# A change to a kernel

A Trainium2 kernel in raw Bass. Each change is traced through the code before it is run; then its result is given, and at the end why.

## The inputs

From the reference program:

~~~python
D_MODEL = 1024
BATCH = 1
SEQ = 256
DEPTH = 1
ROPE_THETA = 500000.0
NORM_EPS = 1e-6
BLOCK_Q = 128
MLA_HEADS = 8
MLA_NOPE_DIM = 64
MLA_ROPE_DIM = 32
MLA_QK_DIM = MLA_NOPE_DIM + MLA_ROPE_DIM
MLA_V_DIM = 64
MLA_Q_RANK = 384
MLA_KV_RANK = 256
MLA_WIDTH = MLA_HEADS * MLA_V_DIM
DIFF_HEADS = 4
DIFF_HEAD_DIM = 64
DIFF_V_DIM = 2 * DIFF_HEAD_DIM
DIFF_ROT_DIM = DIFF_HEAD_DIM // 4
DIFF_QK_WIDTH = DIFF_HEADS * 2 * DIFF_HEAD_DIM
DIFF_WIDTH = DIFF_HEADS * DIFF_V_DIM
N_BRANCHES = 2
IN_SIZES = (MLA_Q_RANK, MLA_KV_RANK, MLA_ROPE_DIM, DIFF_QK_WIDTH, DIFF_QK_WIDTH, DIFF_WIDTH, N_BRANCHES * D_MODEL)
IN_WIDTH = MLA_Q_RANK + MLA_KV_RANK + MLA_ROPE_DIM + 2 * DIFF_QK_WIDTH + DIFF_WIDTH + N_BRANCHES * D_MODEL
FFN_HIDDEN = ((-(-8 * D_MODEL // 3) + 255) // 256) * 256
GRID_W = 64
CTX_LEN = 256
D_MIX = D_MODEL
D_POOL = D_MIX // 2
POOL_WINDOWS = (2, 4, 8, 16)
POOL_GW = D_POOL // len(POOL_WINDOWS)
D_ATTN = D_MIX - D_POOL
NA_HEADS = 8
NA_KH_MAX = 8
def setup_inputs(seed=0):
    out = dict(first_inputs(seed))
    for name, value in second_inputs(seed + 1).items():
        if name != "x":
            out[name + "_2"] = value
    return out
def setup_inputs(seed=0):
    import zlib
    import numpy as np
    out = dict(_drawn_inputs(seed))
    spreads = {}
    factors = {'norm_mix_g': 2.706,
     'b_gate': 2.768,
     'mla_q_norm_g': 8.0,
     'mla_kv_norm_g': 8.0,
     'diff_lambda_k1': 8.0,
     'diff_lambda_q2': 8.0,
     'diff_subln_g': 5.108,
     'norm_ffn_g': 3.403,
     'ada_b_2': 4.395,
     'norm1_g_2': 4.705,
     'pool_scale_2': 2.796,
     'na_rpb_2': 8.0,
     'norm2_g_2': 8.6}
    for name, (base, spread) in spreads.items():
        noise = np.random.default_rng([zlib.crc32(name.encode()), seed]).standard_normal(out[name].shape)
        drawn = base * np.exp(spread * noise) if base else spread * noise
        out[name] = jnp.asarray(drawn.astype(out[name].dtype))
    for name, factor in factors.items():
        out[name] = (out[name] * factor).astype(out[name].dtype)
    return out
~~~

## The kernel

This version passes the check below. Parts that the changes do not touch are left out, as marked.

~~~python
import math
import numpy as np
import concourse.bass as bass
from concourse import mybir
from concourse.alu_op_type import AluOpType as ALU
F32 = mybir.dt.float32
F32R = mybir.dt.float32r
U32 = mybir.dt.uint32
I32 = mybir.dt.int32
BF16 = mybir.dt.bfloat16
ACT = mybir.ActivationFunctionType
AXX = mybir.AxisListType.X
P = 128
# ... lines 14 to 30 left out
PE_H, NKEYS, TOPK = 8, 128, 16
# ... lines 32 to 40 left out
K_IDENT, K_ONES, K_IOTA, K_MASK, K_FREQ = 0, 128, 256, 384, 640
HALF_M, HALF_D = ROPE // 2, DIFF_ROT // 2
N_FREQ = HALF_M + HALF_D
N_CONST = K_FREQ + N_FREQ
RING_SLOTS = 5
BLOCK = 1024
SLOT = 2 * BLOCK
POOL_SHARE = dict(early=-4, early_G=2, ctx_in2=1, w_gate=2, w_up=2, down=2, wq=1)
AHEAD = 3
UNIT = 256
HID_BUFS = 3
ADA_FIRST_BUFS, ADA_BUFS = 3, 4
SELECT_ORDER = "HDHHDHHDHHDHEDEEDEEDEEDEEDEE"
EARLY_BESIDE_G = 21
CTX_UNIT = 8
G_WORDS = NKEYS * T
SBUF_BASE = 16512
OFF = dict(
    gates_T=0, dq=4096, dk=5120, dv=6144, lat=7168, qm=8512, kv=10048, km=12096, lat_hi=13632, lat_lo=14912,
    qm_T=16192, km_T=18240, dq_T=20288, dk_T=21312, o_mla=22336, o_diff=23360,
    xres=24384, xs=26432, score_bufs=26432, prob_T=28480, rope_tmp=29504, rope=30016, small=30304, posi=52288, turns=52296,
    oa_hi=7168, oa_lo=8192, ob_hi=9216, ob_lo=10240, merged=16192, merged_hi=12096, merged_lo=14144,
    c_rows=30688, ada_junk=(51520, 52344), gate_diag=4096, ada_bufs=(47104, 48128, 49152, 0, 1024, 2048, 3072),
# ... lines 64 to 70 stand in the diff
class Events:
    def __init__(self, sem, order=None):
        self.sem, self.count, self.fixed = sem, 0, order is not None
        self.number = {key: n + 1 for n, key in enumerate(order or ())}
    def at(self, *key):
        return self.sem, self.number[key]
    def inc(self, *key):
        self.count += 1
        if self.fixed:
            assert self.number[key] == self.count, (key, self.count)
        else:
            self.number[key] = self.count
        return self.sem, 1
class Waits:
    def __init__(self, eng):
        self.eng, self.passed = eng, {}
    def wait_ge(self, sem, value):
        if value > self.passed.get(id(sem), 0):
            self.eng.wait_ge(sem, value)
            self.passed[id(sem)] = value
# ... lines 91 to 104 left out
TG = 4
N_G = T // TG
# ... lines 107 to 120 left out
    def plain(key, src, kc, n, before=0):
# ... lines 122 to 162 left out
    for at in range(N_UNITS + V_LAG):
# ... lines 164 to 206 left out
def build(nc, a, out, parked_x, parked_g2, parked_units):
    from contextlib import ExitStack
    ctx = ExitStack()
    with ctx:
        sem = lambda name: ctx.enter_context(nc.semaphore(name))
        def place(name, words, dt=F32, offset=None):
            o = OFF[name] if offset is None else offset
            return nc.alloc_sbuf_tensor_at("sb_" + name, [P, words], dt, offset=SBUF_BASE + 4 * o)[:, :]
# ... lines 215 to 260 left out
        banks = [ctx.enter_context(nc.psum_tensor(f"bank{i}", [P, 512], F32)) for i in range(8)]
        bank_full = [sem(f"bank{b}_full") for b in range(8)]
        bank_free = [sem(f"bank{b}_free") for b in range(8)]
        use_of, n_used, idle_banks = {}, [0] * 8, list(range(8))
        def psum(*key):
            return banks[use_of[key][0]]
        def full(*key):
            b, n = use_of[key]
            return bank_full[b], n + 1
        def freed(*key):
            b, n = use_of[key]
            return bank_free[b], n + 1
        def fills(*key):
            return bank_full[use_of[key][0]], 1
        def gives(*key):
            return bank_free[use_of[key][0]], 1
        NORMS = ("x", "ffn", "ctx", "mix", "peer")
        SHIFTED = ("ctx", "mix", "peer")
        pairs_of = lambda names, n=NT: [(s, t) for s in names for t in range(n)]
        units = [("ffn", u) for u in range(N_FFN)] + [("peer", at) for at in range(N_UNITS)]
        att_items = [("causal", i) for i in range(32)] + [("na", i) for i in range(16)]
        squared = Events(sem("squared"))
        rms_done = Events(sem("rms_done"), pairs_of(("x",)) + [("lat", 0), ("lat", 1), ("lat", 2), ("lat", 3), ("od", 0)]
                          + pairs_of(("ffn", "ctx", "mid", "mix", "peer", "end")))
        mean_done = Events(sem("mean_done"))
        scaled = [Events(sem(f"scaled{t}"), pairs_of(NORMS, 2)) for t in range(NT)]
        chunk_lo = Events(sem("chunk_lo"), pairs_of(SHIFTED, 4))
        normed = Events(sem("normed"), pairs_of(("mid", "end")))
        hi_out = Events(sem("hi_out"))
# ... lines 290 to 296 stand in the diff
        rope_done = Events(sem("rope_done"), pairs_of(("kpe", "dq", "dk", "qm")))
        km_nope = Events(sem("km_nope"), [(t,) for t in range(NT)])
        km_pe = Events(sem("km_pe"), [(t,) for t in range(NT)])
        att_max, att_exp, att_inv = (Events(sem(n), att_items) for n in ("att_max", "att_exp", "att_inv"))
        od_mixed = Events(sem("od_mixed"), [(h, qb) for h in range(DIFF_H) for qb in range(NT)])
        od_scaled = Events(sem("od_scaled"), [(t, h) for t in range(NT) for h in range(DIFF_H)])
        gate_open = Events(sem("gate_open"))
        merged_sum, merged_lo = (Events(sem(n), [(j,) for j in range(4)]) for n in ("merged_sum", "merged_lo"))
        ada_done = Events(sem("ada_done"), ADA_STEPS)
        mod_done = Events(sem("mod_done"), [(n,) for n in ("csh1", "csc1", "sh1", "sc1", "sh2", "sc2")])
        hid_gated = Events(sem("hid_gated"), units[N_FFN:])
        hid_hi = Events(sem("hid_hi"))
        hid_lo = Events(sem("hid_lo"), units)
        x5_pool, x5_dve = (Events(sem(n), [(t,) for t in range(NT)]) for n in ("x5_pool", "x5_dve"))
        best_done = Events(sem("best_done"))
        cand_done = Events(sem("cand_done"), [(h,) for h in range(PE_H)])
        places_eq = Events(sem("places_eq"))
        places_done = Events(sem("places_done"), [(h,) for h in range(PE_H - 1)])
        picked = Events(sem("picked"), [(h,) for h in range(PE_H)] + [("weight",)])
        top_exp, top_sub = Events(sem("top_exp")), Events(sem("top_sub"), [()])
        hot_eq, hot_done = Events(sem("hot_eq"), [(q,) for q in range(N_G)]), Events(sem("hot_done"), [(q,) for q in range(N_G)])
        x6_pool = Events(sem("x6_pool"), [(t,) for t in range(NT)])
# ... lines 319 to 326 left out
        act_self, dve_self, pool_self = (Events(sem(f"{n}_self")) for n in ("act", "dve", "pool"))
# ... lines 328 to 341 left out
        iota = const[:, K_IOTA:K_IOTA + P]
# ... lines 343 to 401 left out
        g1row, g2row = place("g1row", D), place("g2row", D)
        ctx_T = pair("ctx", DC)
        zx, zc = token_buf("zx", 2048), token_buf("zc", 1024)
        band = place("band", 2048)
        bands = band.rearrange("p (k g t) -> p k g t", k=NT, g=4)
        pool_w = place("pool_w", 512)
        q_T, k_T, kc_T = (by_chunk(place(n, 1024)) for n in ("q_T", "k_T", "kc_T"))
        attn = token_buf("attn", 512)
        pooled_T = by_chunk(place("pooled_T", 1024))
        gated = place("gated", 1024)
        pq_T = by_chunk(place("pq_T", 4096))
        keys_T = place("keys_T", 2048)
        TW = 2 * NT
        s_all = place("s", 4096).rearrange("p (h g n) -> p h g n", h=PE_H, g=TW)
        s_work = place("s_work", 512).rearrange("p (g n) -> p g n", g=TW)
        v12 = place("v12", 512).rearrange("p (h t w k) -> p h t w k", h=PE_H, t=NT, w=2)
        i12 = place("i12", 512, U32).rearrange("p (h g k) -> p h g k", h=PE_H, g=TW)
        i12f = place("i12f", 512).rearrange("p (h g k) -> p h g k", h=PE_H, g=TW)
        cand = place("cand", 4096).rearrange("p (h t k) -> p h t k", h=PE_H, t=NT)
        cand_work = place("cand_work", 512).rearrange("p (t k) -> p t k", t=NT)
# ... lines 422 to 429 stand in the diff
        weight = place("weight", 256).rearrange("p (t h k) -> p t h k", t=NT, h=PE_H)
        best, total16, inv16 = (stat_col(NT * PE_H) for _ in range(3))
        iota16 = iota[:, 0:TOPK]
        early_buf = [place(f"early{i}", 512, F32, o) for i, o in enumerate(OFF["early"])]
        Gw = place("G", G_WORDS)
        Gv = by_chunk(Gw)
        pT = pick_T.rearrange("p (w t) -> p w t", w=3)
        hot = [place(f"hot{i}", 1024, F32, OFF["hid"] + 1024 * i).rearrange("p (w t n) -> p w t n", w=2, n=P) for i in range(HOT_BUFS)]
        end_i, end_g2_i, end_g_i = span["end_x",][0], span["end_g2",][0], span["end_g",][0]
        end_tmp = Gw[:, 2048:4096].rearrange("p (t d) -> p t d", t=NT)
        HEADS_1 = (("qm", qm, qm_T, [(h * MLA_QK, MLA_QK) for h in range(MLA_H)]),
                   ("km", km, km_T, [(h * MLA_QK, MLA_QK) for h in range(MLA_H)]),
                   ("dq", dq, dq_T, [(h * P, P) for h in range(DIFF_H)]),
                   ("dk", dk, dk_T, [(h * P, P) for h in range(DIFF_H)]))
        HEADS_2 = {"kc": (zc, 0, kc_T), "q": (zx, 512, q_T), "k": (zx, 1024, k_T)}
        causal = []
        for h in range(MLA_H):
            for qb in range(NT):
                causal.append(dict(q=qm_T[0:MLA_QK, h, qb * P:(qb + 1) * P], k=km_T[0:MLA_QK, h, 0:(qb + 1) * P], n=(qb + 1) * P, scale=MLA_QK ** -0.5,
                                   values=[kv[:, t, h * P:(h + 1) * P] for t in range(qb + 1)],
# ... lines 450 to 463 left out
        def tensor_program(e):
            pe = Waits(e)
            def take(*key):
                b = idle_banks.pop(0)
                use_of[key] = (b, n_used[b])
                n_used[b] += 1
                if n_used[b] > 1:
                    pe.wait_ge(bank_free[b], n_used[b] - 1)
                return banks[b]
            def give(*key):
                idle_banks.append(use_of[key][0])
            def norm_turns(stage):
                for c2 in range(DC // 2):
                    bank = take("norm", stage, c2)
# ... lines 478 to 484 left out
                    ins.then_inc(*fills("norm", stage, c2))
                    give("norm", stage, c2)
            def token_panel(key, x, ready):
                first_i, last_i = span[key][0], span[key][-1]
                n = plan[first_i].n
                opened = [take(key, t) for t in range(NT)]
                k0 = 0
                for i in span[key]:
# ... lines 493 to 500 left out
                    for t in range(NT):
                        for k in range(kb):
                            ins = e.matmul(opened[t][:, 0:n], x.hi[:, k0 + k, t * P:(t + 1) * P], lo[:, k, :], start=False, stop=i == last_i and k == kb - 1)
                        if i == last_i:
                            ins.then_inc(*fills(key, t))
# ... lines 506 to 510 left out
                for t in range(NT):
                    give(key, t)
            def feature_panel(key, x, ready):
                first_i, last_i = span[key][0], span[key][-1]
                bank = take(key)
# ... lines 516 to 534 left out
                ins.then_inc(*fills(key))
                release[last_i] = [full(key)]
                give(key)
            def whole(steps):
                for _ in steps:
                    pass
            def rows_onto(acc, key, unit, first, last):
                i0 = span[key][0]
                hid = hid_pair[unit[1] % HID_BUFS]
                for half_ in range(2):
# ... lines 545 to 554 left out
                    for t in range(NT):
                        for k in range(2):
                            ins = e.matmul(psum(acc, 2 * half_ + t)[:, :], hid.hi[:, k, t * P:(t + 1) * P], lo[:, k, :], start=False, stop=last and k == 1)
                        if last:
                            ins.then_inc(*fills(acc, 2 * half_ + t))
# ... lines 560 to 564 left out
            def head_turns(name, src, dst_blocks, *after):
                for i0 in range(0, len(dst_blocks), 2):
                    bank = take(name, i0)
# ... lines 568 to 572 left out
                    ins.then_inc(*fills(name, i0))
                    give(name, i0)
            norm_turns("x")
            xn = act_chunks("x")
            for j in range(2):
                whole(token_panel(("lat", j), act_T, xn))
            for j in range(3):
                whole(token_panel(("d", j), act_T, xn))
                if j == 1:
                    for c in range(5):
                        bank = take("latT", c)
# ... lines 584 to 586 left out
                        ins.then_inc(*fills("latT", c))
                        give("latT", c)
            lat_in = [freed("latT", c) for c in range(5)]
            for j in range(2):
                whole(token_panel(("uq", j), lat_T.part(0, 3), lat_in[0:3]))
            for j in range(2):
                whole(token_panel(("ukv", j), lat_T.part(3, 2), lat_in[3:5]))
            for j in range(2):
                whole(feature_panel(("gate", j), act_T, xn))
# ... lines 596 to 606 left out
            for what, i in CAUSAL_ORDER:
                it = causal[min(i, N_CAUSAL - 1)]
                kc = it["n"] // P
                if what == "scores":
                    bank = take("causal", "scores", i)
# ... lines 612 to 614 left out
                    e.matmul(bank[:, 0:it["n"]], it["q"], it["k"], start=True, stop=True).then_inc(*fills("causal", "scores", i))
                    give("causal", "scores", i)
                elif what == "turn":
                    bank = take("causal", "turn", i)
# ... lines 619 to 621 left out
                    ins.then_inc(*fills("causal", "turn", i))
                    give("causal", "turn", i)
                elif what == "values":
                    bank = take("causal", "values", i)
# ... lines 626 to 634 left out
                    ins.then_inc(*fills("causal", "values", i))
                    give("causal", "values", i)
# ... lines 637 to 639 left out
            for j in range(4):
                whole(feature_panel(("b_mla", j), oa_T, oa_in))
            head_turns("ob", o_diff, [(c * P, P) for c in range(4)], od_scaled.at(1, DIFF_H - 1))
            ob_in = [freed("ob", 0)] * 2 + [freed("ob", 2)] * 2
            for j in range(4):
                whole(feature_panel(("b_diff", j), ob_T, ob_in))
            for j in range(2):
                whole(token_panel(("w_out", j), merged_T, [merged_lo.at(c // 2) for c in range(DC)]))
            norm_turns("ffn")
            hn = act_chunks("ffn")
            for b in range(4):
                take("ffn_acc", b)
            def gate_row(name):
                for half_ in range(2):
                    bank = take(name, half_)
                    pe.wait_ge(*gate_diag.at(name))
                    e.matmul(bank[:, :], ones, diag[:, half_ * 512:(half_ + 1) * 512], start=True, stop=True).then_inc(*fills(name, half_))
                    give(name, half_)
            for u in range(N_FFN + 1):
                if u < N_FFN:
                    whole(feature_panel(("w_gate", u), act_T, hn))
                    if u == 4:
                        gate_row("g1")
                    whole(feature_panel(("w_up", u), act_T, hn))
# ... lines 664 to 667 left out
            for b in range(4):
                give("ffn_acc", b)
            hc = act_chunks("ctx")
            for j in (2, 3):
                whole(token_panel(("ctx_in2", j), ctx_T, hc))
# ... lines 673 to 676 left out
            for j in (1, 2, 3):
# ... lines 678 to 682 left out
                whole(steps)
                if j == 2:
                    head_turns("q", zx, [(512 + c, n) for c, n in blocks4], freed(("in2", 1), 0), freed(("in2", 1), 1))
            def pooled_group(g):
                bank = take("pool", g)
# ... lines 688 to 692 left out
                ins.then_inc(*fills("pool", g))
                give("pool", g)
                bank2 = take("pool_w", g)
                pe.wait_ge(pool_w_in, 16)
                pe.wait_ge(*freed("pool", g))
                e.matmul(bank2[:, 0:T], pool_w[:, g * P:(g + 1) * P], pooled_T[:, g, :], start=True, stop=True).then_inc(*fills("pool_w", g))
                give("pool_w", g)
# ... lines 700 to 710 left out
            for what, i in NA_ORDER:
                h, qb, lo = i // NT, i % NT, i // NT % 2 * 64
                if what == "scores":
                    q = q_T[lo:lo + 64, h // 2, qb * P:(qb + 1) * P]
                    for part, kk in enumerate((k_T, kc_T)):
                        bank = take("na", "scores", i, part)
# ... lines 717 to 719 left out
                        e.matmul(bank[:, 0:T], q, kk[lo:lo + 64, h // 2, :], start=True, stop=True).then_inc(*fills("na", "scores", i, part))
                    for part in range(2):
                        give("na", "scores", i, part)
                elif what == "turn":
                    bank = take("na", "turn", i)
# ... lines 725 to 727 left out
                    ins.then_inc(*fills("na", "turn", i))
                    give("na", "turn", i)
                elif what == "values":
                    bank = take("na", "values", i)
                    pe.wait_ge(*freed("na", "turn", i))
                    for t in range(NT):
                        pe.wait_ge(*freed(("in2", 3), t))
                        pe.wait_ge(*freed(("ctx_in2", 3), t))
                    o = h // 2 * P
                    vals = [zx[:, k, 1536 + o:1536 + o + P] for k in range(NT)] + [zc[:, k, 512 + o:512 + o + P] for k in range(NT)]
                    for k in range(4):
                        ins = e.matmul(bank[:, 0:P], pt_ring[i % 2][:, k * P:(k + 1) * P], vals[k], start=k == 0, stop=k == 3)
                    ins.then_inc(*fills("na", "values", i))
                    give("na", "values", i)
                elif what == "beside":
                    next(beside, None)
            head_turns("mixa", attn, blocks4, freed("na", "values", N_NA - 1))
            mix_in = [freed("pool_w", g) for g in range(4)] + [freed("mixa", 0)] * 2 + [freed("mixa", 2)] * 2
            for j in range(2):
# ... lines 747 to 752 stand in the diff
                pe.wait_ge(keys_in, 16)
                for t in range(NT):
                    for w in range(2):
                        o, c = (2 * t + w) * P, 2 * h + w
                        ins = e.matmul(bank[:, o:o + P], pq_T[:, c, t * P:(t + 1) * P], keys_T[:, c * P:(c + 1) * P], start=True, stop=True)
                ins.then_inc(*fills("s", h))
                give("s", h)
            n_h = n_e = 0
            for what in SELECT_ORDER:
                if what == "H":
                    panel = feature_panel(("wq", n_h), act_T, h2)
                    next(panel)
                    if n_h > 1:
                        key_scores(n_h - 1)
                    whole(panel)
                    if n_h == 0:
                        key_scores(0)
                    n_h += 1
                elif what == "E":
# ... lines 772 to 775 left out
                    whole(panel)
                    n_e += 1
            early_panel = None
            for what, n, b in expert_matrix_order():
                if what == "u":
                    if b == 0:
                        early_panel = feature_panel(("uT", n), act_T, h2)
                    next(early_panel, None)
                elif what == "picks":
                    for t in range(NT):
                        bank = take("picks", t)
                        pe.wait_ge(*picked.at(PE_H - 1))
                        pe.wait_ge(*picked.at("weight"))
                        for w, src in enumerate((pick[:, 2 * t], pick[:, 2 * t + 1], weight[:, t])):
                            ins = e.transpose(bank[:, w * P:(w + 1) * P], src.rearrange("p h k -> p (h k)"), ident)
                        ins.then_inc(*fills("picks", t))
                        give("picks", t)
                else:
                    bank, h = take("G", n), hot[n % HOT_BUFS]
                    pe.wait_ge(*hot_done.at(n))
                    for j in range(TG):
# ... lines 797 to 802 stand in the diff
                if at < N_UNITS and UNIT_ORDER[at] >= EARLY:
                    whole(feature_panel(("uT", UNIT_ORDER[at]), act_T, h2))
                if at >= V_LAG:
                    v = at - V_LAG
                    rows_onto("peer_acc", ("v", v), ("peer", v), v == 0, v == N_UNITS - 1)
        hid_used = {}
        def scalar_program(e):
            act = Waits(e)
            done_hi = [0]
            let_go = set()
            def hi_until(key, n=None):
                end = min(span[key][-1 if n is None else n] + AHEAD, len(plan) - 1)
                while done_hi[0] <= end:
                    i = done_hi[0]
                    if i >= R and not plan[i - R].split and i - R not in let_go:
                        break
                    done_hi[0] += 1
                    if plan[i].split:
                        act.wait_ge(*in_slot(i))
                        e.activation(flat_of(i, "hi"), flat_of(i, "raw"), ACT.Copy).then_inc(hi_done[i % R], 1)
# ... lines 823 to 836 left out
            def norm_out(stage, gain, shift=None, gain_ready=()):
                for c2 in range(DC // 2):
# ... lines 839 to 847 left out
                    else:
# ... lines 849 to 854 left out
                        ins.then_inc(*gives("norm", stage, c2))
            def copy_out(dst, src, *key):
                act.wait_ge(*full(*key))
                e.activation(dst, src, ACT.Copy).then_inc(*gives(*key))
# ... lines 859 to 921 left out
            for what, i in CAUSAL_ORDER:
# ... lines 923 to 931 left out
                elif what == "values":
# ... lines 933 to 942 left out
                    e.activation(dst, psum("causal", "values", i)[:, it["part"]], ACT.Copy, scale=inv_of[i % 4]).then_inc(*gives("causal", "values", i))
# ... lines 944 to 963 left out
            for u in range(N_FFN + 1):
                if u < N_FFN:
# ... lines 966 to 970 left out
                    e.activation(hid_raw[i], by_chunk(psum(("w_gate", u))[:, :]), ACT.Silu).then_inc(*gives(("w_gate", u)))
# ... lines 972 to 1023 left out
            for what, i in NA_ORDER:
                h, qb, lo = i // NT, i % NT, i // NT % 2 * 64
                buf = sb_ring[i % 4]
                if what == "scores":
# ... lines 1028 to 1030 left out
                    e.activation(buf[:, T:2 * T], psum("na", "scores", i, 1)[:, 0:T], ACT.Copy, scale=NA_SCALE).then_inc(*gives("na", "scores", i, 1))
# ... lines 1032 to 1040 left out
                elif what == "values":
                    act.wait_ge(*att_inv.at("na", i))
                    act.wait_ge(*full("na", "values", i))
                    e.activation(attn[:, qb, h * 64:(h + 1) * 64], psum("na", "values", i)[:, lo:lo + 64], ACT.Copy, scale=inv_of[i % 4]).then_inc(*gives("na", "values", i))
# ... lines 1045 to 1053 left out
            def early_out(u):
# ... lines 1055 to 1057 left out
                e.activation(by_chunk(early_buf[b]), by_chunk(psum(("uT", u))[:, :]), ACT.Gelu).then_inc(*gives(("uT", u)))
# ... lines 1059 to 1061 left out
            for what in SELECT_ORDER:
                if what == "H":
                    hi_until(("wq", n_h))
                    copy_out(pq_T[:, 2 * n_h:2 * n_h + 2, :], by_chunk(psum(("wq", n_h))[:, :]), ("wq", n_h))
                    copy_out(s_all[:, n_h], psum("s", n_h)[:, :].rearrange("p (g n) -> p g n", g=TW), "s", n_h)
# ... lines 1067 to 1071 left out
                else:
                    if n_d == PE_H:
                        act.wait_ge(*top_sub.at())
                        e.activation(topv, topv, ACT.Exp).then_inc(*top_exp.inc())
                    n_d += 1
            order = list(expert_matrix_order())
            for at in range(len(order) + G_LATER):
                if at < len(order) and order[at][0] == "u":
                    hi_until(("uT", order[at][1]), order[at][2])
                elif at < len(order) and order[at][0] == "G":
                    q = order[at][1]
                    act.wait_ge(*hot_eq.at(q))
                    for j in range(TG):
                        h = hot[q % HOT_BUFS][:, 1, j, :]
                        ins = e.activation(h, h, ACT.Copy, scale=pT[:, 2, q * TG + j:q * TG + j + 1])
                    ins.then_inc(*hot_done.inc(q))
                if at >= G_LATER:
                    what, n, b = order[at - G_LATER]
                    if what == "G":
# ... lines 1091 to 1096 left out
                        copy_out(Gv[:, :, n * TG:(n + 1) * TG], psum("G", n)[:, :].rearrange("p (t i) -> p i t", t=TG), "G", n)
                    elif b == 1:
                        early_out(n)
            for at in range(N_UNITS + V_LAG):
                if at < N_UNITS:
                    i, u = at % HID_BUFS, UNIT_ORDER[at]
                    if u >= EARLY:
# ... lines 1104 to 1107 left out
                        e.activation(hid_raw[i], by_chunk(psum(("uT", u))[:, :]), ACT.Gelu).then_inc(*gives(("uT", u)))
# ... lines 1109 to 1121 left out
        x6_dve = Events(sem("x6_dve"), [(t,) for t in range(NT)])
        def vector_program(e):
# ... lines 1124 to 1136 left out
            def own(ins):
                ins.then_inc(*dve_self.inc())
                dve.wait_ge(*dve_self.at())
# ... lines 1140 to 1149 left out
            def mod_columns(name):
# ... lines 1151 to 1153 left out
                if "sc" in name:
                    own(ins)
                    ins = e.scalar_tensor_tensor(mcol[name], mcol[name], 1.0, col("norm2_g" if name == "sc2" else "norm1_g", 0, DC), ALU.add, ALU.mult)
                if name in ("g1", "g2"):
                    own(ins)
# ... lines 1159 to 1168 left out
            def squares(stage, t, src, junk):
                own(e.tensor_tensor_reduce(junk, src, src, 1.0, 0.0, ALU.mult, ALU.add, rms[stage, t][0]))
# ... lines 1171 to 1182 left out
            def norm_lo(stage, gain=None, dst=None):
                dst = act_T if dst is None else dst
                for c2 in range(DC // 2):
                    if gain is not None:
# ... lines 1187 to 1190 left out
                        ins.then_inc(*gives("norm", stage, c2))
                    else:
# ... lines 1193 to 1195 left out
                        own(e.tensor_copy(to.hi, v))
                        e.tensor_tensor(to.lo, v, to.hi.bitcast(F32), ALU.subtract).then_inc(*chunk_lo.inc(stage, c2))
            def copy_out(dst, src, *key):
                dve.wait_ge(*full(*key))
                e.tensor_copy(dst, src).then_inc(*gives(*key))
# ... lines 1201 to 1204 left out
            def pair_lo(name, i0, dst):
                dve.wait_ge(*hi_out.at(name, i0))
                e.tensor_tensor(dst.lo, by_chunk(psum(name, i0)[:, :]), dst.hi.bitcast(F32), ALU.subtract).then_inc(*gives(name, i0))
# ... lines 1208 to 1220 left out
            own(e.tensor_copy(posf, posi))
            dve.wait_ge(const_in, 16)
            for t in range(NT):
                own(e.tensor_scalar(ang[:, t * N_FREQ:(t + 1) * N_FREQ], freq, posf[:, t:t + 1], None, ALU.mult))
# ... lines 1225 to 1228 left out
            own(e.tensor_scalar(turns, ang, 1.0 / two_pi, None, ALU.mult))
            own(e.tensor_copy(nturn, turns))
            own(e.scalar_tensor_tensor(red, nturn, -c1, ang, ALU.mult, ALU.add))
            for c in (c2, c3):
                own(e.scalar_tensor_tensor(red, nturn, -c, red, ALU.mult, ALU.add))
            def wrapped(v):
                own(e.tensor_scalar(tmp, v, math.pi, -two_pi, ALU.is_gt, ALU.mult))
                own(e.tensor_tensor(v, v, tmp, ALU.add))
                own(e.tensor_scalar(tmp, v, -math.pi, two_pi, ALU.is_lt, ALU.mult))
                own(e.tensor_tensor(v, v, tmp, ALU.add))
# ... lines 1239 to 1241 left out
            own(e.tensor_scalar(ang, red, math.pi / 2, None, ALU.add))
            wrapped(ang).then_inc(*angle.inc("cos"))
            dve.wait_ge(lam_in, 16)
            for i in range(2):
                ins = e.tensor_tensor_reduce(lam_junk, lam_rows[:, 2 * i * DIFF_D:(2 * i + 1) * DIFF_D], lam_rows[:, (2 * i + 1) * DIFF_D:(2 * i + 2) * DIFF_D],
                                             1.0, 0.0, ALU.mult, ALU.add, lam_s[:, i:i + 1])
                if i == 0:
                    own(ins)
            ins.then_inc(*lam_step.inc("dots"))
            dve.wait_ge(*lam_exp.at())
            own(e.tensor_scalar(lam_neg, lam_e[:, 1:2], -LAMBDA_INIT, None, ALU.add))
            e.tensor_tensor(lam_neg, lam_neg, lam_e[:, 0:1], ALU.subtract).then_inc(*lam_step.inc("minus"))
            take_ada("lat", 1)
            for j, dst in enumerate((dq, dk, dv)):
# ... lines 1256 to 1269 left out
                if j == 1:
                    for c in range(5):
                        dve.wait_ge(*hi_out.at("latT", c))
                        g = cols[:, COLS["q_norm_g"][0] + c:COLS["q_norm_g"][0] + c + 1]
                        e.scalar_tensor_tensor(lat_T.lo[:, c, :], psum("latT", c)[:, 0:T], g, lat_T.hi[:, c, :].bitcast(F32), ALU.mult, ALU.subtract).then_inc(*gives("latT", c))
# ... lines 1275 to 1314 left out
            for what, i in CAUSAL_ORDER:
                it = causal[min(i, N_CAUSAL - 1)]
                buf = sb_ring[i % 4][:, 0:it["n"]]
                if what == "scores":
                    dve.wait_ge(*(full("causal", "turn", i - 4) if i >= 4 else full("norm", "x", DC // 2 - 1)))
                    dve.wait_ge(*full("causal", "scores", i))
                    e.scalar_tensor_tensor(buf, psum("causal", "scores", i)[:, 0:it["n"]], it["scale"], mask[:, 2 * P - it["n"]:2 * P], ALU.mult, ALU.add).then_inc(*gives("causal", "scores", i))
# ... lines 1322 to 1338 left out
            for t in range(NT):
                for h in range(DIFF_H):
                    v = o_diff[:, t, h * P:(h + 1) * P]
                    dve.wait_ge(*od_mixed.at(h, t))
                    own(e.tensor_tensor_reduce(rope_tmp[:, 256:384], v, v, 1.0, 0.0, ALU.mult, ALU.add, tot[:, t * DIFF_H + h:t * DIFF_H + h + 1]))
            mean_of("od", 0, DIFF_V)
            dve.wait_ge(*rms_done.at("od", 0))
            own(e.tensor_scalar(r, r, 1.0 - LAMBDA_INIT, None, ALU.mult))
# ... lines 1347 to 1351 left out
            for j in range(4):
# ... lines 1353 to 1355 left out
                e.tensor_tensor(merged[:, 2 * j:2 * j + 2, :], by_chunk(psum(("b_mla", j))[:, :]), gates_T[:, 2 * j:2 * j + 2, :], ALU.mult).then_inc(*gives(("b_mla", j)))
# ... lines 1357 to 1359 left out
            for j in range(4):
# ... lines 1361 to 1364 left out
                e.tensor_tensor(gb, by_chunk(psum(("b_diff", j))[:, :]), gb, ALU.mult).then_inc(*gives(("b_diff", j)))
# ... lines 1366 to 1371 left out
            for j in range(2):
                lo_until(("w_out", j))
                for t in range(NT):
                    v = xr[:, t, 512 * j:512 * (j + 1)]
                    dve.wait_ge(*full(("w_out", j), t))
                    e.tensor_tensor(v, psum(("w_out", j), t)[:, :], v, ALU.add).then_inc(*gives(("w_out", j), t))
# ... lines 1378 to 1399 left out
            for u in range(N_FFN + 1):
                if u < N_FFN:
# ... lines 1402 to 1411 left out
                    e.tensor_tensor(hid_raw[i], by_chunk(psum(("w_up", u))[:, :]), hid_raw[i], ALU.mult).then_inc(*gives(("w_up", u)))
# ... lines 1413 to 1423 left out
            for half_ in range(2):
                for t in range(NT):
                    v = xr[:, t, half_ * 512:(half_ + 1) * 512]
                    dve.wait_ge(*full("ffn_acc", 2 * half_ + t))
                    e.tensor_tensor(v, psum("ffn_acc", 2 * half_ + t)[:, :], v, ALU.add).then_inc(*gives("ffn_acc", 2 * half_ + t))
# ... lines 1429 to 1438 left out
                    e.scalar_tensor_tensor(xv[:, t, :], xv[:, t, :], rms[stage, t][2], cut_of(gain_i, "full")[:, 0, :], ALU.mult, ALU.mult).then_inc(*normed.inc(stage, t))
# ... lines 1440 to 1465 left out
            def beside_na():
# ... lines 1467 to 1475 left out
                for g in range(4):
# ... lines 1477 to 1479 left out
                    e.scalar_tensor_tensor(act_T.lo[:, g, :], psum("pool_w", g)[:, 0:T], col("pool_scale", g), act_T.hi[:, g, :].bitcast(F32), ALU.mult, ALU.subtract).then_inc(*gives("pool_w", g))
# ... lines 1481 to 1485 left out
            for what, i in NA_ORDER:
                h, qb = i // NT, i % NT
                buf = sb_ring[i % 4]
                if what == "scores":
# ... lines 1490 to 1495 left out
                    e.scalar_tensor_tensor(buf[:, 0:T], psum("na", "scores", i, 0)[:, 0:T], NA_SCALE, cut_of(blk, "full")[:, 0, o:o + T], ALU.mult, ALU.add).then_inc(*gives("na", "scores", i, 0))
# ... lines 1497 to 1513 left out
            for j in range(2):
                lo_until(("w_out2", j))
                c = slice(512 * j, 512 * (j + 1))
                for t in range(NT):
# ... lines 1518 to 1522 left out
                    dve.wait_ge(*full(("w_out2", j), t))
                    e.tensor_tensor(g, psum(("w_out2", j), t)[:, :], g1row[:, c], ALU.mult).then_inc(*gives(("w_out2", j), t))
                    if j == 1:
                        dve.wait_ge(*freed(("w_out2", 1), t))
                        e.tensor_tensor(xr[:, t, c], g, xr[:, t, c], ALU.add).then_inc(*x5_dve.inc(t))
            norm_both("peer", xr, [x5_pool.at(1), x5_dve.at(1)], [full("na", "turn", N_NA - 1)])
            norm_lo("peer")
            def top16(rows):
                for x, _, vals, _ in rows:
                    ins = e.max(vals[:, 0:8], x)
                own(ins)
                for x, work, vals, _ in rows:
                    ins = e.match_replace(work, vals[:, 0:8], x, LOWEST)
                ins.then_inc(*dve_self.inc())
                for x, _, vals, idx in rows:
                    e.max_index(idx[:, 0:8], vals[:, 0:8], x)
                dve.wait_ge(*dve_self.at())
                for _, work, vals, _ in rows:
                    ins = e.max(vals[:, 8:16], work)
                own(ins)
# ... lines 1543 to 1553 stand in the diff
                own(top16([(cand[:, h, t, :], cand_work[:, t, :], topv[:, NT * h + t, :], topi[:, NT * h + t, :]) for t in range(NT)]))
                ti = topi[:, NT * h:NT * (h + 1), :]
                each = lambda c, n: c.unsqueeze(1).to_broadcast([P, n, TOPK])
                e.tensor_tensor(ab[:, h, :, 0, :], ti, each(four, NT), ALU.logical_shift_right)
                own(e.tensor_tensor(ab[:, h, :, 1, :], ti, each(fifteen, NT), ALU.bitwise_and))
                own(e.tensor_tensor(abf[:, h], ab[:, h].rearrange("p t w k -> p (t w) k"), each(nought, TW), ALU.add))
# ... lines 1560 to 1566 stand in the diff
            def sum_places(h):
                if h < PE_H - 1:
                    dve.wait_ge(*places_done.at(h))
                e.tensor_reduce(pick[:, :, h, :], eq[:, h % 2], AXX, ALU.add).then_inc(*picked.inc(h))
            dve.wait_ge(*x5_pool.at(1))
            n_h = n_d = n_e = 0
            for what in SELECT_ORDER:
                if what == "H":
                    lo_until(("wq", n_h))
                    n_h += 1
                elif what == "E":
                    lo_until(("uT", n_e))
                    n_e += 1
                else:
                    h = n_d
                    if h < PE_H:
                        best_keys(h)
                    if h >= 2:
                        sum_places(h - 2)
                    if h >= 1:
                        best_pairs(h - 1)
                        if h == PE_H:
                            own(e.tensor_copy(best, topv[:, :, 0]))
                            e.tensor_tensor(topv, topv, best.unsqueeze(2).to_broadcast([P, NT * PE_H, TOPK]), ALU.subtract).then_inc(*top_sub.inc())
                        match_places(h - 1)
                    n_d += 1
            sum_places(PE_H - 1)
            dve.wait_ge(*top_exp.at())
            own(e.tensor_reduce(total16, topv, AXX, ALU.add))
            own(e.reciprocal(inv16, total16))
            e.tensor_tensor(weight.rearrange("p t h k -> p h t k"), topv.rearrange("p (h t) k -> p h t k", t=NT),
                            inv16.rearrange("p (h t) -> p h t", t=NT).unsqueeze(3).to_broadcast([P, PE_H, NT, TOPK]), ALU.mult).then_inc(*picked.inc("weight"))
            for what, n, b in expert_matrix_order():
                if what == "u":
                    lo_until(("uT", n), b, 1)
                elif what == "picks":
                    for t in range(NT):
                        copy_out(pT[:, :, t * P:(t + 1) * P], psum("picks", t)[:, 0:3 * P].rearrange("p (w t) -> p w t", w=3), "picks", t)
                    for t in range(NT):
                        dve.wait_ge(*freed("picks", t))
                else:
                    h = hot[n % HOT_BUFS]
# ... lines 1609 to 1616 stand in the diff
                    i, u = at % HID_BUFS, UNIT_ORDER[at]
                    if u >= EARLY:
                        lo_until(("uT", u))
                        dve.wait_ge(*freed(("uT", u)))
                    else:
                        n_loaded[i] += 1
                        dve.wait_ge(hid_in[i], 16 * n_loaded[i])
                    dve.wait_ge(*freed("G", N_G - 1))
                    e.tensor_tensor(hid_raw[i], hid_raw[i], Gv[:, 2 * u:2 * u + 2, :], ALU.mult).then_inc(*hid_gated.inc("peer", at))
                    hid_left(("peer", at), i)
                if at >= V_LAG:
                    lo_until(("v", at - V_LAG))
            x6, g2 = cut_of(end_i, "full"), cut_of(end_g2_i, "full")
            dve.wait_ge(*in_slot(end_g2_i))
            dve.wait_ge(*in_slot(end_i))
            for half_ in range(2):
                c = slice(half_ * 512, (half_ + 1) * 512)
                for t in range(NT):
                    n = 2 * half_ + t
                    g = Gw[:, n * 512:(n + 1) * 512]
                    dve.wait_ge(*full("peer_acc", n))
                    e.tensor_tensor(g, psum("peer_acc", n)[:, :], g2[:, 0, c], ALU.mult).then_inc(*gives("peer_acc", n))
# ... lines 1639 to 1644 left out
        def pool_program(e):
# ... lines 1646 to 1658 left out
            def inverse_rms(stage, t):
# ... lines 1660 to 1662 left out
                e.tensor_tensor(r, mean, half if n == 1 else half.to_broadcast([P, n]), ALU.pow).then_inc(*rms_done.inc(stage, t))
            def rope(name, v, c0, heads, stride, half_n, f0, *ready):
                for w in ready:
                    pool.wait_ge(*w)
                pool.wait_ge(*trig.at("cos"))
                for t in range(NT):
                    w = v[:, t, 0:heads * stride].rearrange("p (h s) -> p h s", s=stride)
                    x1, x2 = w[:, :, c0:c0 + half_n], w[:, :, c0 + half_n:c0 + 2 * half_n]
                    co = cos_t[:, t * N_FREQ + f0:t * N_FREQ + f0 + half_n].unsqueeze(1).to_broadcast([P, heads, half_n])
                    si = sin_t[:, t * N_FREQ + f0:t * N_FREQ + f0 + half_n].unsqueeze(1).to_broadcast([P, heads, half_n])
                    n = heads * half_n
                    tm = [rope_tmp[:, i * 128:i * 128 + n].rearrange("p (h s) -> p h s", s=half_n) for i in range(4)]
                    pool.wait_ge(rope_done.sem, rope_done.count)
                    e.tensor_tensor(tm[0], x1, co, ALU.mult)
                    e.tensor_tensor(tm[1], x2, si, ALU.mult)
                    e.tensor_tensor(tm[2], x2, co, ALU.mult)
                    e.tensor_tensor(tm[3], x1, si, ALU.mult).then_inc(*pool_self.inc())
                    pool.wait_ge(*pool_self.at())
                    e.tensor_tensor(x1, tm[0], tm[1], ALU.subtract)
                    e.tensor_tensor(x2, tm[2], tm[3], ALU.add).then_inc(*rope_done.inc(name, t))
            e.dma_start(posi, a["pos"]).then_inc(pos_in, 16)
            e.dma_start(lam_rows, a["lam"].partition_broadcast(P)).then_inc(lam_in, 16)
            e.dma_start(subln, a["subln"].partition_broadcast(P)).then_inc(subln_in, 16)
# ... lines 1686 to 1694 stand in the diff
            for j in range(2):
                lo_until(("lat", j))
            for j in range(2):
                for t in range(NT):
                    pool.wait_ge(*freed(("lat", j), t))
            rope("kpe", kpe, 0, 1, ROPE, HALF_M, 0)
            for j in range(3):
                lo_until(("d", j))
                if j == 0:
                    for t in range(2 * NT):
                        inverse_rms("lat", t)
            for name, v, j in (("dq", dq, 0), ("dk", dk, 1)):
                rope(name, v, 0, 8, DIFF_D, HALF_D, HALF_M, *[freed(("d", j), t) for t in range(NT)])
            for j in range(2):
                lo_until(("uq", j))
            rope("qm", qm, NOPE, MLA_H, MLA_QK, HALF_M, 0, *[freed(("uq", j), t) for j in range(2) for t in range(NT)])
            for j in range(2):
                lo_until(("ukv", j))
            pool.wait_ge(*rope_done.at("kpe", 1))
            for t in range(NT):
# ... lines 1715 to 1717 left out
                e.tensor_copy(km_h[:, :, NOPE:MLA_QK], kpe[:, t, :].unsqueeze(1).to_broadcast([P, MLA_H, ROPE])).then_inc(*km_pe.inc(t))
# ... lines 1719 to 1770 left out
            def pairs_and_places(h):
                if h < PE_H:
                    pool.wait_ge(*best_done.at(h))
                    e.tensor_tensor(cand[:, h].rearrange("p t (a b) -> p t a b", a=TOPK),
                                    v12[:, h, :, 0, :].unsqueeze(3).to_broadcast([P, NT, TOPK, TOPK]),
                                    v12[:, h, :, 1, :].unsqueeze(2).to_broadcast([P, NT, TOPK, TOPK]), ALU.add).then_inc(*cand_done.inc(h))
                if 1 <= h < PE_H:
                    v = eq[:, (h - 1) % 2]
                    pool.wait_ge(*places_eq.at(h - 1))
                    e.tensor_tensor(v, v, i12f[:, h - 1].unsqueeze(2).to_broadcast([P, TW, TOPK, TOPK]), ALU.mult).then_inc(*places_done.inc(h - 1))
# ... lines 1781 to 1940 left out
~~~

## The check

Each version is built for the chip and then run in the instruction-level simulator with its race detector on. The run must end, and the outputs must be finite and agree with the reference within bounds. A version can fail by a data race, a semaphore race, a deadlock, NaN or inf, wrong values, a read of memory that it has not written, or a refusal by the build. The simulator fills memory that was never written with NaN and refuses most reads of bytes that still belong to an earlier tile. The race detector takes semaphore waits and drains, with what follows from them, as order. Queue order serves between TensorE's matmuls and transposes, except in the row-tile case below; on another engine it does not order a compute instruction's write after an earlier compute instruction's read, whatever the distance. It also counts as data races, when nothing orders them, two engines on one PSUM bank and 32-partition quadrant, reads included; two matmuls from different row tiles of one tiling mode into one bank and quadrant; and two Pool instructions in which different Q7 cores both read or both write the same 16 partitions, the cores being counted from each operand's start partition. A wait on an engine's compute instruction covers its earlier compute instructions. Most reads of SBUF or PSUM bytes last written under another tensor's name are refused, padding included.

## Change 1, to the kernel above

~~~diff
--- before.py
+++ after.py
@@ -64,7 +64,7 @@
     ctx_hi=8192, ctx_lo=10240, zx=12288, zc=16384, q_T=18432, k_T=19456, kc_T=20480, attn=21504, pooled_T=22528,
     mix_hi=0, mix_lo=2048, g1row=5120, g2row=30720, gated=18432, band=6144, pool_w=23552, shifted=28480,
     s=0, cand=4096, pq_T=8192, eq=12288, s_work=14336, cand_work=14848, v12=18432, i12=18944, i12f=19456, abf=19968, keys_T=20480,
-    topv=15360, topi=15616, ints=52864, ab=15872, pick=16384, weight=16896,
+    topv=15360, topi=15616, ab=15872, pick=16384, weight=16896,
     early=(22528, 23040, 23552, 52288),
     G=0, act_hi=32768, act_lo=34816, ring=36864, hid=36864 + 5 * 2048, const=50176, cols=50840, mod=50968, stat=51024, pick_T=51520,
 )
@@ -290,7 +290,6 @@
         trig = Events(sem("trig"))
         angle = Events(sem("angle"), [("sin",), ("cos",)])
         lam_step = Events(sem("lam_step"), [("dots",), ("minus",)])
-        ints_set = Events(sem("ints_set"), [()])
         lam_exp, silu_c = Events(sem("lam_exp")), Events(sem("silu_c"))
         gate_diag = Events(sem("gate_diag"), [("g1",), ("g2",)])
         lat_scaled = Events(sem("lat_scaled"), [(t, j) for t in range(NT) for j in range(2)])
@@ -422,8 +421,6 @@
         eq = place("eq", 2048).rearrange("p (b g k a) -> p b g k a", b=2, g=TW, a=TOPK)
         topv = place("topv", 256).rearrange("p (g k) -> p g k", k=TOPK)
         topi = place("topi", 256, U32).rearrange("p (g k) -> p g k", k=TOPK)
-        ints = place("ints", 8, U32)
-        four, fifteen, nought = (ints[:, i:i + 1] for i in range(3))
         ab = place("ab", 512, U32).rearrange("p (h t w k) -> p h t w k", h=PE_H, t=NT, w=2)
         abf = place("abf", 512).rearrange("p (h g k) -> p h g k", h=PE_H, g=TW)
         pick = place("pick", 512).rearrange("p (g h k) -> p g h k", g=TW, h=PE_H)
@@ -747,6 +744,7 @@
                 whole(token_panel(("w_out2", j), act_T, mix_in))
             norm_turns("peer")
             h2 = act_chunks("peer")
+            take("numbers")
             def key_scores(h):
                 bank = take("s", h)
                 pe.wait_ge(*freed(("wq", h)))
@@ -797,6 +795,7 @@
                         ins = e.matmul(bank[:, j * P:(j + 1) * P], h[:, 1, j, :], h[:, 0, j, :], start=True, stop=True)
                     ins.then_inc(*fills("G", n))
                     give("G", n)
+            give("numbers")
             for b in range(4):
                 take("peer_acc", b)
             for at in range(N_UNITS + V_LAG):
@@ -1543,11 +1542,19 @@
                 for _, work, vals, idx in rows:
                     ins = e.max_index(idx[:, 8:16], vals[:, 8:16], work)
                 return ins
+            b, n = use_of["numbers",]
+            numbers = banks[b][:, :]
+            iota_p, whole = numbers[:, 0:P], numbers[:, P:P + 3].bitcast(U32)
+            four, fifteen, nought = (whole[:, i:i + 1] for i in range(3))
+            dve.wait_ge(bank_free[b], n)
+            e.tensor_copy(iota_p, iota)
+            for c, value in ((four, 4), (fifteen, 15), (nought, 0)):
+                ins = e.memset(c, value)
+            own(ins)
             def best_keys(h):
                 dve.wait_ge(*freed("s", h))
                 top16([(s_all[:, h, g, :], s_work[:, g, :], v12[:, h, g // 2, g % 2, :], i12[:, h, g, :]) for g in range(TW)]).then_inc(*best_done.inc(h))
                 dve.wait_ge(*best_done.at(h))
-                dve.wait_ge(*ints_set.at())
                 e.tensor_tensor(i12f[:, h], i12[:, h], nought.unsqueeze(1).to_broadcast([P, TW, TOPK]), ALU.add)
             def best_pairs(h):
                 dve.wait_ge(*cand_done.at(h))
@@ -1560,7 +1567,7 @@
             def match_places(h):
                 v = eq[:, h % 2]
                 e.tensor_tensor(v, abf[:, h].unsqueeze(3).to_broadcast([P, TW, TOPK, TOPK]),
-                                iota16.unsqueeze(1).unsqueeze(1).to_broadcast([P, TW, TOPK, TOPK]), ALU.is_equal).then_inc(*places_eq.inc(h))
+                                iota_p[:, 0:TOPK].unsqueeze(1).unsqueeze(1).to_broadcast([P, TW, TOPK, TOPK]), ALU.is_equal).then_inc(*places_eq.inc(h))
                 if h == PE_H - 1:
                     dve.wait_ge(*places_eq.at(h))
                     own(e.tensor_tensor(v, v, i12f[:, h].unsqueeze(2).to_broadcast([P, TW, TOPK, TOPK]), ALU.mult))
@@ -1609,8 +1616,9 @@
                     if n >= HOT_BUFS:
                         dve.wait_ge(*full("G", n - HOT_BUFS))
                     toks = slice(n * TG, (n + 1) * TG)
-                    e.tensor_tensor(h, iota.unsqueeze(1).unsqueeze(1).to_broadcast([P, 2, TG, P]),
+                    e.tensor_tensor(h, iota_p.unsqueeze(1).unsqueeze(1).to_broadcast([P, 2, TG, P]),
                                     pT[:, 0:2, toks].unsqueeze(3).to_broadcast([P, 2, TG, P]), ALU.is_equal).then_inc(*hot_eq.inc(n))
+            e.tensor_copy(best[:, 0:1], iota_p[:, 0:1]).then_inc(*gives("numbers"))
             n_loaded = [0] * HID_BUFS
             for at in range(N_UNITS + V_LAG):
                 if at < N_UNITS:
@@ -1686,9 +1694,6 @@
             for i, name in enumerate(("c", "c_ctx")):
                 e.dma_start(c_rows[:, i * D:(i + 1) * D], a[name].partition_broadcast(P)).then_inc(c_in, 16)
             e.memset(half, -0.5).then_inc(*pool_self.inc())
-            for col_, value in ((four, 4), (fifteen, 15), (nought, 0)):
-                ins = e.memset(col_, value)
-            ins.then_inc(*ints_set.inc())
             pool.wait_ge(*pool_self.at())
             for t in range(NT):
                 inverse_rms("x", t)
~~~

### Trace

1. The hunks, in order.
 - OFF: `ints=52864` is removed.
 - Events: `ints_set` is removed.
 - Placement: the 8-word U32 tile `ints` and its views `four, fifteen, nought` are removed.
 - PE: `take("numbers")` after `act_chunks("peer")`; one of the eight banks is held.
 - PE: `give("numbers")` after the G loop, before the four `peer_acc` takes.
 - DVE: the bank is looked up; after a wait on `bank_free[b]`, iota goes to columns 0..127 and 4, 15, 0 to columns 128..130 as U32. The `ints_set` wait is dropped.
 - DVE: `match_places` reads `iota_p[:, 0:TOPK]`.
 - DVE: the hot comparison reads `iota_p`; afterwards a copy of one column into `best` carries `gives("numbers")`.
 - Pool: three memsets and the `ints_set` increment are removed.

2. Removed block on Pool. Does a needed wait go with it? `e.memset(half, -0.5).then_inc(*pool_self.inc())` is still followed by `pool.wait_ge(*pool_self.at())`. The only printed wait on `ints_set` was in `best_keys`, and it is removed too. The constants now come from DVE, ordered by `own(ins)`, whose wait on the last memset covers the earlier copy and memsets. This closes.

3. Operand legality. The Trainium skill's PSUM page lets VectorE write 4-byte dtypes in PSUM and take at most one tensor input from it. Writes are F32 and U32, both 4 bytes. The pairs are `ti` (SBUF) with `four` or `fifteen`; `ab` with `nought`; `i12` with `nought`; `abf` with `iota_p`; and `pT` with `iota_p`. Each has one PSUM input. Columns 0..130 lie inside the 512-word bank. GpSimd's `pairs_and_places` accesses `eq`, `i12f`, `v12` and `cand`, none of them the new bank. This closes.

4. Who writes the bytes first? `iota` is in `const`, and `dve.wait_ge(const_in, 16)` stands far earlier on DVE. The columns read are 0..127 and 128..130, all written under the bank's own name. Values 0..127 are exact in F32. Names: `whole` is rebound inside `vector_program`, while the function `whole` belongs to `tensor_program`, so neither hides the other.

5. May DVE write while an older use of the bank is live? `take` stores `use_of[key] = (b, n_used[b])`, say (b, n), then raises `n_used[b]` to n+1. The PE wait is for `n_used[b] - 1` = n. DVE waits `bank_free[b]` >= n, which means uses 0..n-1 have all been given back. The increment n+1 comes from DVE's own later copy, so no other increment can meet this wait. No collision and no semaphore race arise here.

6. Release. The copy into `best[:, 0:1]` follows the last hot comparison on DVE, so its increment covers the earlier reads. `best` was last read by the `top_sub` subtraction. ACT waits `top_sub.at()` and then increments `top_exp`, and DVE waits `top_exp.at()`, so the overwrite is ordered. `bank_free[b]` becomes n+1, which is what the next `take` of b asks for (`n_used[b] - 1` = n+1). The free side balances.

7. Does the full side balance as well? Ordinary uses have four parts: `take`, `ins.then_inc(*fills(key))`, a reader's `full(key)`, and `gives(key)`. `fills` adds 1 to `bank_full[b]`, and `full` returns `n + 1` for use index n, so it supposes that every earlier use filled exactly once. For "numbers" the added PE lines are only `take("numbers")` and `give("numbers")`. `give` is the Python line `idle_banks.append(...)` and emits nothing. The DVE lines contain `bank_free` and `gives` only. No added line increments `bank_full[b]`.
 With numbers, take n = 20 as an illustration. Uses 0..19 raised `bank_full[b]` to 20. "numbers" is use 20 and leaves it at 20. The next use is index 21; its fill makes 21, but `full` asks for 22.

8. Is bank b used again? Between the take and the give, b is absent from `idle_banks`, so the s, wq, uT, picks and G uses rotate over seven others and their counts stay right. At `give("numbers")` any other open panel has to be settled. G banks are given directly after filling, and early panels give at their own end. With the other seven idle, b is appended as the eighth. The four `peer_acc` takes pop positions 1..4. The uT panels with `UNIT_ORDER[at] >= EARLY` pop 5, 6, 7, then b as the fourth, each given back at the end of its panel. The constant EARLY is left out. `SELECT_ORDER` has 11 E letters and `EARLY_BESIDE_G` is 21, which suggests about 32 early units; the key matrix is 128 x 128 = 16384 experts over `UNIT` = 256, or 64 units. Some 32 late panels then remain, far more than four.

9. First, middle and last late panels. The first three use banks with matching counts, so ACT's Gelu and its `gives` proceed. The fourth uses b: PE's take waits `bank_free[b]` >= n+1, satisfied by DVE's release. The matmuls run, and `bank_full[b]` goes from n to n+1. ACT's evacuation of that panel into `hid_raw[i]` must wait on `full(("uT", u))`, which is n+2; the wait line stands in left-out lines 1104 to 1107, but `copy_out` and every printed evacuation show that form, and `release[last_i] = [full(key)]` records the same number for the ring.

10. Could a later fill supply the missing 1? The next use of b comes four late panels on. Its take waits `bank_free[b]` >= n+2, which only ACT's Gelu with `gives(("uT", u))` on the stuck panel provides. ACT waits for the second fill, and PE waits for ACT before it. In the meantime DVE waits `freed(("uT", u))` before gating the unit, so `hid_gated` stops and the v rows stop too. No last trip is reached.

11. Seven banks during selection and G: is there an earlier stall? PE now waits on the use seven takes back. ACT frees wq, s and uT in its own order; G copies lag by `G_LATER`, whose value is left out. Three hot buffers bound DVE to three turns ahead. The printed lines show no stall before the peer units.

12. Weighing. Operands, PSUM access order and the release are sound. The fault is the missing `bank_full` increment for the held use, which puts each later `full` on that bank one too high. It does not depend on the schedule. The forecast is a hang in the peer units, at the first late panel that takes that bank.

Verdict before the run: it deadlocks (chance of passing: 4 in 100).

### Result

The version deadlocked.

~~~text
DeadlockException: Deadlock detected!
simulate(): machine quiescent with 62 timeline(s) still parked — deadlock:
  core 0 I-11968: parked on SemWait { wait: SyncWait { sync_type: semaphore, id: 122, ant_name: Some("bank2_full"), wait_mode: sem_ge_imm, wait_value: Some(43), wait_reg: None }, receive_overhead_ns: 8 }
  core 0 I-14483: parked on SemWait { wait: SyncWait { sync_type: semaphore, id: 130, ant_name: Some("bank2_free"), wait_mode: sem_ge_imm, wait_value: Some(43), wait_reg: None }, receive_overhead_ns: 7 }
[cut]
~~~

## Trying a fix

Steps 7 and 9 found it: with n = 41, the fill after "numbers" raises bank2_full to 42 while `full` asks 43; bank2_free's 43 is that panel's missing release. The cut message names no engines. DVE's iota copy must supply the held use's one fill.

~~~diff
--- before.py
+++ after.py
@@ -1548,5 +1548,5 @@
             four, fifteen, nought = (whole[:, i:i + 1] for i in range(3))
             dve.wait_ge(bank_free[b], n)
-            e.tensor_copy(iota_p, iota)
+            e.tensor_copy(iota_p, iota).then_inc(*fills("numbers"))
             for c, value in ((four, 4), (fifteen, 15), (nought, 0)):
                 ins = e.memset(c, value)
~~~

The copy raises `bank2_full` to 42, so the next fill makes the 43 that `full` asks for. The new increment follows DVE's wait on `bank_free[b]`, hence the earlier fills and their readers; PE's next fill follows `gives("numbers")`, hence this copy. A second engine on this semaphore therefore races with no wait seen. No space is added. The values, hidden so far by the hang, are the remaining risk. Chance of passing: 91 in 100.

The patched version passed the check.

The run confirms the count and shows the values within bounds in the simulator; the patched version was not run on a chip. The patch cures the fault and gives up no overlap or part of the change. In "DVE's iota copy must supply the held use's one fill", "must" is too strong: the memset of `nought` could carry it, if the wait after it named that count instead of `own`'s.

## Why change 1 failed

The deciding rule is the code's bookkeeping: `full` derives its target from the use index, so each earlier use owes one fill. Before the change the constants stood in SBUF under `ints_set`, and the printed uses of a bank were filled by PE through `fills`. A chip would be harmed too (not run): the Trainium skill's page on debugging hangs lists unsatisfiable semaphore waits as a cause.

The trace in hindsight. The forecast was right, and step 7 decided it: "No added line increments `bank_full[b]`". Step 9 took the exact wait from left-out lines 1104 to 1107, and step 8 inferred about 32 late panels with `EARLY` not printed. Step 9's "every printed evacuation show that form" is false: `pair_lo` and the `lat_T.lo` write wait on `hi_out` and not on `full`. The forecast does not need it, since the message shows the wait on `bank2_full`. A late uT panel as the victim is likely; the message names no panel. Step 11 left the lag `G_LATER` open; the patched version holds the same bank, so the seven-bank stretch completes there. Its "three hot buffers" has no printed support, because `HOT_BUFS` is left out, and its "use seven takes back" is not exact: `idle_banks` returns banks in the order of the gives, and an `s` bank taken inside a `wq` panel is given back before that panel's own bank. That version also settles steps 3, 5 and 6 for the simulator: operands, bank access order and release passed.

To carry over. When a change adds a use of a bank from a pool whose full and free targets are derived from a use count, and the bank is used again later, check that the new use raises both semaphores by what the count supposes, whichever engine does it. A missed fill that the new use itself does not wait for shows only at a later use of that bank.
